# A change to a kernel

A Trainium2 kernel in Tile. Each change is traced through the code before it is run; then its result is given, and at the end why.

## The inputs

From the reference program:

~~~python
D_MODEL = 2048
BATCH = 1
SEQ = 256
DEPTH = 1
MEM_LEN = 256
RMS_EPS = 1e-6
MLSTM_HEADS = 4
MLSTM_WIDTH = D_MODEL // 2
MLSTM_V_DIM = MLSTM_WIDTH // MLSTM_HEADS
MLSTM_QK_DIM = MLSTM_V_DIM // 2
MLSTM_QK_WIDTH = MLSTM_HEADS * MLSTM_QK_DIM
MLSTM_CHUNK = 64
GATE_SOFTCAP = 15.0
RWKV_WIDTH = D_MODEL // 2
RWKV_HEAD = 64
RWKV_HEADS = RWKV_WIDTH // RWKV_HEAD
RWKV_DECAY_RANK = 64
RWKV_A_RANK = 64
RWKV_GATE_RANK = 160
RWKV_GN_EPS = 64e-5
MLSTM_COLS = (MLSTM_QK_WIDTH, MLSTM_QK_WIDTH, MLSTM_WIDTH, MLSTM_WIDTH, MLSTM_HEADS, MLSTM_HEADS)
RWKV_COLS = (RWKV_WIDTH, RWKV_WIDTH, RWKV_WIDTH, RWKV_DECAY_RANK, RWKV_A_RANK, RWKV_GATE_RANK)
MLSTM_TOTAL = sum(MLSTM_COLS)
RWKV_TOTAL = sum(RWKV_COLS)
GATE_TOTAL = 2 * D_MODEL
IN_COLS = MLSTM_TOTAL + RWKV_TOTAL + GATE_TOTAL
XATTN_HEADS = 4
XATTN_HEAD_DIM = 128
XATTN_WIDTH = XATTN_HEADS * XATTN_HEAD_DIM
D_FF = 4 * D_MODEL
CONV_WIDTH = 3
kernel_name = "hybrid_mlstm_rwkv7_gated_xattn_convffn"
~~~

The reference program's inputs, by name, type and shape:

~~~text
x: float32 [1, 256, 2048]
mem: float32 [1, 256, 2048]
mix_pre_norm: float32 [1, 2048]
w_in: float32 [1, 2048, 10536]
mlstm_b_i: float32 [1, 4]
mlstm_b_f: float32 [1, 4]
mlstm_head_norm: float32 [1, 1024]
rwkv_mu: float32 [1, 3360]
rwkv_w0: float32 [1, 1024]
rwkv_w_up: float32 [1, 64, 1024]
rwkv_a0: float32 [1, 1024]
rwkv_a_up: float32 [1, 64, 1024]
rwkv_g_up: float32 [1, 160, 1024]
rwkv_k_k: float32 [1, 1024]
rwkv_k_a: float32 [1, 1024]
rwkv_r_k: float32 [1, 16, 64]
rwkv_ln_g: float32 [1, 1024]
rwkv_ln_b: float32 [1, 1024]
w_branch_a: float32 [1, 1024, 2048]
w_branch_b: float32 [1, 1024, 2048]
w_mix_out: float32 [1, 2048, 2048]
mix_post_norm: float32 [1, 2048]
xattn_pre_norm: float32 [1, 2048]
mem_norm: float32 [1, 2048]
xattn_wq: float32 [1, 2048, 512]
xattn_wkv: float32 [1, 2048, 1024]
xattn_wo: float32 [1, 512, 2048]
xattn_post_norm: float32 [1, 2048]
ffn_pre_norm: float32 [1, 2048]
ffn_w_up: float32 [1, 2048, 16384]
ffn_conv_w: float32 [1, 3, 16384]
ffn_conv_b: float32 [1, 16384]
ffn_w_down: float32 [1, 8192, 2048]
ffn_post_norm: float32 [1, 2048]
~~~

## The kernel

This version passes the check below. Parts that the changes do not touch are left out, as marked.

~~~python
import math
from contextlib import ExitStack
import numpy as np
import concourse.bass as bass
import concourse.tile as tile
from concourse import mybir
F32 = mybir.dt.float32
F32R = mybir.dt.float32r
AF = mybir.ActivationFunctionType
ALU = mybir.AluOpType
AX = mybir.AxisListType
P = 128
D = 2048
S = 256
KD = D // P
EPS = 1e-6
GN_EPS = 64e-5
CAP = 15.0
DECAY = -math.exp(-0.5)
DFF = 8192
_COLS = [
    ("mixg", 16), ("xg", 16), ("mg", 16), ("fg", 16), ("hn", 8), ("mu", 27),
# ... lines 23 to 25 left out
PC = {}
# ... lines 27 to 30 left out
NPAR = _o
_CC = [("id", 128), ("sm", 64), ("im", 64), ("bd", 64)]
CC = {}
# ... lines 34 to 37 left out
NCON = _o
class Meter:
    def __init__(self, eng, fixed, per):
        self.eng, self.fixed, self.per, self.spent = eng, fixed, per, 0.0
    def __getattr__(self, name):
        f = getattr(self.eng, name)
        if name == "dma_start":
            return f
        def call(out, *a, **k):
            n = 1
            for w in out.shape[1:]:
                n *= w
            self.spent += self.fixed + self.per * n
            return f(out, *a, **k)
        return call
class Spread:
    RATE_D, RATE_A, CAP = 640.0, 820.0, 1200.0
    def __init__(self, act, dve):
        self.act, self.dve = act, dve
        self.bulk, self.back, self.chains = [], [], []
        self.cd = self.ca = 0.0
        self.tick = 0
    def _piece(self, s):
        d0, a0 = self.dve.spent, self.act.spent
        try:
            next(s["gen"])
        except StopIteration:
            s["done"] = True
        self.cd -= self.dve.spent - d0
        self.ca -= self.act.spent - a0
        if s["done"]:
            for l in (self.bulk, self.back, self.chains):
                if s in l:
                    l.remove(s)
    def add(self, gen, chain=0, phase=0, back=False, ahead_of=None, free=False):
        s = {"gen": gen, "done": False, "gap": chain, "next": self.tick + phase, "free": free}
        if ahead_of in self.back:
            self.back.insert(self.back.index(ahead_of), s)
        else:
            (self.chains if chain else self.back if back else self.bulk).append(s)
        return s
    def half(self):
# ... lines 80 to 82 left out
        for s in self.bulk[:1] + self.back[:2]:
            if self.cd > 0 and self.ca > 0 and not s["done"]:
                had = self.cd, self.ca
                self._piece(s)
# ... lines 87 to 92 left out
    def until(self, s, ready):
        while not ready():
            self._piece(s)
    def patience(self, s, n):
        for _ in range(n):
            if s["done"]:
                break
            yield
        self.need(s)
    def need(self, s):
        while s and not s["done"]:
            if s in self.bulk:
                self._piece(self.bulk[0])
            elif s in self.back:
                self._piece(self.back[0])
            else:
                self._piece(s)
def layer(tc, d, dbg=None):
    with ExitStack() as ctx:
        ctx.enter_context(tc.manual_schedule())
        _layer(ctx, tc, tc.nc, d, dbg or (lambda n, t: None))
def _layer(ctx, tc, nc, d, dbg):
# ... lines 115 to 117 left out
    cp = ctx.enter_context(tc.tile_pool(name="cp", bufs=1))
    wp = ctx.enter_context(tc.tile_pool(name="wp", bufs=4))
    mp = ctx.enter_context(tc.tile_pool(name="mp", bufs=1))
    pp = ctx.enter_context(tc.tile_pool(name="pp", bufs=4, space=bass.MemoryType.PSUM))
    def U(name, shape=None, dt=F32):
        return mp.tile(shape or [P, 8, S], dt, tag="U", bufs=7, name=name)
    def T2(name, shape=None, dt=F32):
        return mp.tile(shape or [P, 2, S], dt, tag="T2", bufs=6, name=name)
    def big(name, shape=None, dt=F32):
        return mp.tile(shape or [P, KD, S], dt, tag="big", bufs=2, name=name)
    def hT(name):
        return mp.tile([P, KD, S], F32R, tag="hT", bufs=2, name=name)
    def C(name, tag, shape=None, dt=F32):
        return mp.tile(shape or [P, S], dt, tag=tag, bufs=1, name=name)
    def small(name, shape, bufs=2):
        return mp.tile(shape, F32, tag="sm_" + name, bufs=bufs, name=name)
    def acc(name, shape=None):
        return pp.tile(shape or [P, 512], F32, tag="acc", bufs=4, name=name)
    def aux(name, shape=None):
        return pp.tile(shape or [P, 512], F32, tag="aux", bufs=4, name=name)
    def mm(out, lhsT, rhs, start=True, stop=True):
        pe.matmul(out, lhsT, rhs, start=start, stop=stop, skip_group_check=True)
    def keep_warm(n):
        q = aux("warm", [P, P])
        for _ in range(n):
            mm(q, ones.broadcast_to((P, P)), ones.broadcast_to((P, P)))
    x0 = [U("x0"), U("x1")]
    xq = [x0[c // 4][:, c % 4 * 2:c % 4 * 2 + 2] for c in range(8)]
    par = cp.tile([P, NPAR], F32, name="par")
    act.dma_start(par[:, 0:16], d["par"][:, 0:16])
    con = cp.tile([P, NCON], F32, name="con")
    up = C("up", "bg0", [P, 1024])
    def pcol(n, i=0, w=1):
        return par[:, PC[n] + i:PC[n] + i + w]
    def ccol(n, w, o=0):
        return con[:, CC[n] + o:CC[n] + o + w]
    ident = ccol("id", 128)
    E2 = [slice(0, 64), slice(64, 128)]
    mhalf = cp.tile([P, 16], F32, name="mhalf")
# ... lines 157 to 159 left out
    ones = cp.tile([P, 1], F32, name="ones")
    pool.memset(ones, 1.0)
    bones = cp.tile([P, P], F32R, name="bones")
# ... lines 163 to 167 left out
    seg = C("seg", "m1")
    pool.memset(seg, 1.0)
    pool.memset(seg[:, 0:S:64], 0.0)
    om = cp.tile([P, 27], F32, name="om")
    oka = cp.tile([P, 8], F32, name="oka")
    def rstd_of(out, ss, n, eps=EPS):
        v = small("var", [P, 8])[:, 0:out.shape[1]]
        dve.tensor_scalar(v, ss, 1.0 / n, eps, op0=ALU.mult, op1=ALU.add)
        pool.tensor_tensor(out, v, mhalf[:, 0:out.shape[1]], op=ALU.pow)
    def tables(name):
        nc.scalar.preload_act_table_set(name)
        act.spent += 1280.0
    def split(hi, lo, src):
        act.copy(hi, src)
        dve.tensor_sub(lo, src, hi)
    def split_gain(hi, lo, src, g):
        act.activation(hi, src, AF.Identity, scale=g)
        dve.scalar_tensor_tensor(lo, src, g, hi, op0=ALU.mult, op1=ALU.subtract)
    def bc(ap, n):
        return ap.unsqueeze(1).broadcast_to((ap.shape[0], n, ap.shape[1]))
    class Stat:
        def __init__(self, name, tag="ysb1", sq="au"):
            self.name, self.tag, self.sq = name, tag, sq
            self.rc = cp.tile([P, 2], F32, name=name + "_c")
            self.n = 0
            self.done = False
        def start(self):
            self.acc = C(self.name, self.tag, [P, 2, S])
        def square(self):
            return C("sq", f"{self.sq}{self.n % 2}", [P, 2, S])
        def add(self, src):
            if self.n == 0:
                self.start()
                act.activation(self.acc, src, AF.Square)
            else:
                q = self.square()
                act.activation(q, src, AF.Square)
                dve.tensor_add(self.acc, self.acc, q)
            self.n += 1
        def fold(self):
            dve.tensor_add(self.acc[:, 0], self.acc[:, 0], self.acc[:, 1])
        def ones_of(self, vs, start=False, stop=False):
            if start:
                self.q = aux("stb", [P, S])
            for i, v in enumerate(vs):
                mm(self.q, ones.broadcast_to((P, P)), v, start=start and i == 0, stop=stop and i + 1 == len(vs))
        def last(self):
            self.rb = cp.tile([P, S], F32, tag="strb", bufs=1, name=self.name + "_b")
            act.activation(self.rb, self.q, AF.Ln, scale=1.0 / D, bias=epsc)
            act.activation(self.rb, self.rb, AF.Exp, scale=-0.5)
            self.done = True
        def column(self):
            q = aux("st", [P, 2])
            for t in range(2):
                mm(q[:, t:t + 1], self.acc[:, 0, t * P:(t + 1) * P], ones, start=(t == 0))
            rstd_of(self.rc, q, D)
            self.done = True
        def row(self):
            q = aux("stb", [P, S])
            for t in range(2):
                mm(q[:, t * P:(t + 1) * P], self.rc[:, t:t + 1].broadcast_to((P, P)), ident)
            return q
        def column_of_sums(self, n=1):
            self.fold()
            for _ in range(n):
                yield
            self.column()
            self.done = False
            for _ in range(n):
                yield
            self.done = True
        def early_column(self):
            self.fold()
            for _ in range(5):
                yield
            self.column()
        def finish(self, n=2):
            yield from self.column_of_sums(n)
            self.rb = cp.tile([P, S], F32, tag="strb", bufs=1, name=self.name + "_b")
            dve.tensor_copy(self.rb, self.row())
            yield
    blocks = []
    def block(kind, srcs, xs, evac, before=None, cols=512, pool_=None, pre=None, bankwise=False, tail=0):
        blocks.append(dict(kind=kind, srcs=srcs, xs=xs, evac=evac, before=before, cols=cols,
                           pool=pool_ or acc, pre=pre, task=None, bankwise=bankwise, tail=tail))
        return blocks[-1]
    KICK = {16: 0, 26: 1, 32: 0, 52: 1, 60: 0, 104: 0, 108: 0, 111: 0, 116: 0, 117: 1, 120: 1, 134: 0, 140: 0, 144: 1,
            159: 1, 168: 0, 215: 0, 218: 1, 235: 0, 242: 0, 256: 0, 280: 1}
    class Feed:
        def __init__(self, order):
            self.kind = [k for k, s in order]
            self.src = [s for k, s in order]
            self.raw, self.st, self.nd, self.ns, self.nl = {}, {}, 0, 0, 0
            self.sm = [big(f"w0{i}", [P, 4, 2, 512]) for i in range(2)]
        def begin(self):
            r = self.raw[0] = self.sm[0][:, 0]
            for j in range(2):
                sp.dma_start(xq[0][:, j], d["x"][:, j])
                act.dma_start(r[:, j], self.src[0][:, j])
            act.dma_start(par[:, 16:NPAR], d["par"][:, 16:NPAR])
            act.activation(mhalf[:, 0:1], mhalf[:, 0:1], AF.Copy)
            self.nd = 1
        def dma(self, upto):
            while self.nd <= min(upto, len(self.src) - 1):
                s = self.src[self.nd]
                if self.nd < 8:
                    r = self.sm[self.nd // 4][:, self.nd % 4]
                else:
                    r = wp.tile(list(s.shape), F32, tag="raw", bufs=4, name="raw")
                sp.dma_start(r, s)
                self.raw[self.nd] = r
                self.nd += 1
        def staged(self, name, r, i):
            k, c = r.shape[1:]
            kick = KICK.get(i)
            e = -(-c // 64) * 64
            o = 0 if c >= 512 and self.kind[i] == "tm" else 16
            if kick is not None:
                o, e = (24, e + 24) if kick == 0 else (o, e + 8)
            w = wp.tile([P, 1024 + 128], F32R, tag=name, bufs=4, name=name)
            return w[:, o:o + k * e].rearrange("p (k c) -> p k c", k=k)[:, :, 0:c]
        def hi(self, upto):
            while self.ns <= min(upto, len(self.src) - 1):
                self.dma(self.ns)
                r = self.raw[self.ns]
                wh = self.staged("wh", r, self.ns)
                nc.scalar.copy(wh, r)
                self.st[self.ns] = [wh, None]
                self.ns += 1
        def first(self):
            r, wh, wl = self.raw.pop(0), self.staged("wh", self.src[0], 0), self.staged("wl", self.src[0], 0)
            nc.vector.tensor_copy(wh[:, 0], r[:, 0])
            for kj in range(2):
                x_split(0, kj)
                if kj:
                    nc.scalar.copy(wh[:, 1], r[:, 1])
                nc.vector.tensor_sub(wl[:, kj], r[:, kj], wh[:, kj])
            self.st[0] = [wh, wl]
            self.ns = self.nl = 1
        def lo(self, upto):
            self.hi(upto)
            while self.nl <= min(upto, len(self.src) - 1):
                r = self.raw.pop(self.nl)
                wl = self.staged("wl", r, self.nl)
                nc.vector.tensor_sub(wl, r, self.st[self.nl][0])
                self.st[self.nl][1] = wl
                self.nl += 1
    def halves(banks, wx, first, last, g):
        wh, wl, xh, xl = wx
        c = slice(g * S, (g + 1) * S)
        for t in range(2):
            o, r = banks[g][:, t], slice(t * P, t * P + P)
            mm(o, xh[:, r], wh[:, c], start=(first and t == 0), stop=False)
            mm(o, xl[:, r], wh[:, c], start=False, stop=False)
            mm(o, xh[:, r], wl[:, c], start=False, stop=last)
    def tm_products(o, t, c, wx, first, last):
        wh, wl, xh, xl = wx
        t = slice(t // P * P, t // P * P + P)
        c = slice(c, c + o.shape[1])
        mm(o, xh[:, t], wh[:, c], start=first, stop=False)
        mm(o, xl[:, t], wh[:, c], start=False, stop=False)
        mm(o, xh[:, t], wl[:, c], start=False, stop=last)
    def visits():
        out = []
        for b in blocks:
# ... lines 333 to 337 left out
            elif b is entry[0]:
                out += [(v, c, c + 1) for c in range(n) for v in entry]
            elif b is not entry[1]:
                out.append((b, 0, n))
        return out
    def run():
# ... lines 344 to 351 left out
        for b, c0, c1 in order:
            if c0 == 0:
                if len(pend) >= 2 and b["pool"] is acc:
                    side.need(pend[-2])
                if b["before"]:
# ... lines 357 to 359 left out
                for _ in range(n):
                    if b["pool"] is acc:
                        if len(ring) >= 4:
                            side.need(ring[-4]["task"])
# ... lines 364 to 366 left out
                if b["bankwise"]:
                    b["apart"] = aux("fm", [P, S])
            banks, nm, k = b["banks"], b["cols"] // P, b["k"]
            nk = sum(s.shape[1] for s in b["srcs"])
# ... lines 371 to 375 left out
            for ci, s in enumerate(srcs):
# ... lines 377 to 383 left out
                feed.dma(i + 6)
                wh, wl = feed.st.pop(i)
                for kj in range(s.shape[1]):
                    xh, xl = b["xs"](k) if kj else ahead
                    first, last = k == 0, k == nk - 1
                    if b["kind"] == "fm":
                        steps = []
                        for m in range(nm):
                            o = banks[m // 2][:, m % 2]
                            a, c = wh[:, kj, m * P:(m + 1) * P], wl[:, kj, m * P:(m + 1) * P]
                            steps.append([(o, a, xh, first and m % 2 == 0, False), (o, c, xh, False, last),
                                          (o, a, xl, False, False)])
                        if first and entry and b is entry[0]:
# ... lines 397 to 404 left out
                    elif b is xv:
                        for g in range(2):
                            halves(banks, (wh[:, kj], wl[:, kj], xh, xl), first, last, g)
                    else:
                        for g, o in enumerate(banks):
                            n = o.shape[1]
                            tm_products(o, g * P * n // b["cols"], g * n % b["cols"], (wh[:, kj], wl[:, kj], xh, xl),
                                        first, last)
                            if len(banks) == 4 and g == 1:
                                side.half()
# ... lines 415 to 419 left out
            if nt:
# ... lines 421 to 423 left out
                for s in tail:
                    w = feed.st.pop(i)
                    for kj in range(s.shape[1]):
                        steps.append((w[0][:, kj], w[1][:, kj]) + tuple(ahead[len(steps)]))
# ... lines 428 to 430 left out
                for g, o in enumerate(banks):
# ... lines 432 to 440 left out
                    else:
# ... lines 442 to 444 left out
                        for ti, (si, m) in enumerate(turns):
# ... lines 446 to 448 left out
                            c = slice((g * 2 + m) * P, (g * 2 + m + 1) * P)
                            q = b["apart"] if g and m else o[:, m]
                            mm(q, wh[:, c], xh, start=ti == 0 or (bool(g and m) and si == 0), stop=False)
                            mm(q, wh[:, c], xl, start=False, stop=False)
# ... lines 453 to 467 left out
    def W(name, blk):
        return [d[name][blk, c] for c in range(d[name].shape[1])]
    hh, hl = hT("hh"), hT("hl")
    xs0 = lambda k: (hh[:, k], hl[:, k])
    st0 = Stat("st0")
    def x_split(c, j):
        split_gain(hh[:, c * 2 + j], hl[:, c * 2 + j], xq[c][:, j], pcol("mixg", c * 2 + j))
    def x_piece(c):
        for j in range(2):
            x_split(c, j)
    def x_load(c):
        sp.dma_start(xq[c], d["x"][:, c * 2:c * 2 + 2])
# ... lines 480 to 493 left out
    def pre_sm(ci, feed):
        if ci == 0:
            sp.dma_start(up[0:64], d["w_up"])
        if ci == 1:
            sp.dma_start(up[64:128], d["a_up"])
    M, tasks = {}, {}
    flip = [0]
    def PR():
        flip[0] += 1
        if flip[0] % 2:
            M["pr"] = C("pr", "bg1", [P, 2, 2, S])
        return M["pr"][:, 1 - flip[0] % 2]
    def shiftmix(out, pr, mi, rows=slice(0, P)):
        act.activation(out[rows], pr[rows], AF.Copy, scale=om[rows, mi:mi + 1])
        dve.scalar_tensor_tensor(out[rows, 1:S], pr[rows, 0:S - 1], pcol("mu", mi)[rows], out[rows, 1:S],
                                 op0=ALU.mult, op1=ALU.add)
    def statistic():
        dve.tensor_scalar(om, pcol("mu", 0, 27), -1.0, 1.0, op0=ALU.mult, op1=ALU.add)
        dve.tensor_scalar(oka, pcol("ka", 0, 8), -1.0, 1.0, op0=ALU.mult, op1=ALU.add)
        for c in (6, 7):
            st0.add(xq[c])
            yield
        yield from st0.finish(3)
    def sm_evac(ps):
        s1, s2 = T2("smw"), C("smr", "mt1", [P, 2, 96])
        pool.memset(s2, 0.0)
        for t in range(2):
# ... lines 521 to 524 left out
        for _ in range(3):
# ... lines 526 to 530 left out
        for t in range(2):
            pe.transpose(p2[0:96, t * P:(t + 1) * P], s2[:, t], ident)
        wa, gl = C("wa", "m0"), T2("gl")
        gl0, gl1 = gl[:, 0], gl[:, 1]
        shiftmix(wa, pr[:, 0], 24)
# ... lines 536 to 538 left out
        R = [T2("rows") for _ in range(4)]
# ... lines 540 to 543 left out
        act.activation(wa[0:64], wa[0:64], AF.Tanh)
        tasks["smr"] = side.add(sm_rest(wa, gl0, gl1), back=True)
        yield
    def sm_rest(wa, gl0, gl1):
# ... lines 548 to 560 left out
        for _ in range(4):
# ... lines 562 to 580 left out
    cols = cp.tile([P, 8, 4], F32, name="cols")
    enm = cp.tile([P, 2, 4], F32, name="enm")
    IS, YQ, YF = 6, 2, 2
    CI = {(0, 0): 0, (0, 1): 1, (0, 2): 2, (0, 3): 3, (1, 2): 4, (1, 3): 5}
    id4 = cp.tile([4, 4], F32R, name="id4")
    def gates():
        act.copy(id4, con[0:4, 0:4])
        RT = M["rows"]
        R = [RT[i // 2][0:4, i % 2] for i in range(8)]
# ... lines 590 to 634 left out
        for _ in range(4):
# ... lines 636 to 648 left out
        for _ in range(4):
# ... lines 650 to 671 left out
    pce = cp.tile([P, 8, 4], F32, name="pce")
    def r_evac(hf):
        def gen(ps):
            if hf == 0:
                yield from statistic()
                M["rr"] = U("rr")
            for g in range(2):
                pr = PR()
                dve.tensor_mul(pr, ps[g], bc(st0.rb, 2))
                yield
                for j in range(2):
                    p = hf * 4 + g * 2 + j
                    shiftmix(M["rr"][:, p], pr[:, j], p)
                yield
# ... lines 686 to 707 left out
        KR, BK, at, lw, rr = M["KR"], M["BK"], M["at"], M["lw"], M["rr"]
# ... lines 709 to 754 left out
    def head_sums(name, v):
        h, l = T2("hsh", dt=F32R), T2("hsl", dt=F32R)
        yield
        split(h, l, v)
        for _ in range(4):
            yield
        q = aux(name, [P, 2, S])
        for j in range(2):
            mm(q[:, j], bones, h[:, j], stop=False)
            mm(q[:, j], bones, l[:, j], start=False)
        return q
    def inverses():
        yield from side.patience(tasks["k"], 60)
        KR, BK = M["KR"], M["BK"]
        flat = lambda v: v.rearrange("p a b -> p (a b)")
        L = C("L", "au0", [P, 32, 32])
# ... lines 771 to 786 left out
        A = C("A", "au1", [P, 32, 32])
# ... lines 788 to 807 left out
    def start_rwkv():
        if M.get("inv") and ("v", 0) in M and ("v", 1) in M and "r" not in tasks:
            tasks["r"] = side.add(rwkv(), chain=GAP, phase=4)
# ... lines 811 to 835 left out
    def bonus(hf):
        yield from side.patience(tasks["k"], 60)
        M["bv"] = M["vT"]
        for g in range(2):
            p0 = hf * 4 + g * 2
            q = yield from head_sums("bon", M["rr"][:, p0:p0 + 2])
            dve.tensor_mul(M["bv"][:, p0:p0 + 2], q, M["vT"][:, p0:p0 + 2])
            yield
    T = [cp.tile([P, 4, 64], F32, name=f"T{hf}") for hf in range(2)]
    GAP = 3
    def rwkv():
# ... lines 847 to 850 left out
        H = range(2)
# ... lines 852 to 856 left out
        au = [C("au", f"au{hf}", [P, 2, 2, 4, 64]) for hf in H]
# ... lines 858 to 862 left out
        def gram(c, hf):
            qs = [aux("gram", [P, 4, 128]) for _ in H]
            for j in range(4):
                for e in H:
                    mm(qs[e][:, j], flat(BK[E2[e], hf * 4 + j, c]), flat(KR[E2[e], hf * 4 + j, c]))
            def evac():
                for e in H:
                    dve.tensor_mul(ab[hf][:, e], qs[e][:, :, 0:64], bc(sm, 4))
                    dve.tensor_mul(gr[hf][c % 2][:, e], qs[e][:, :, 64:128], bc(im, 4))
            return evac
        def turn(q, c, hf, js):
            for j in js:
                pe.transpose(q[:, j - js[0]], flat(BK[:, hf * 4 + j, c]), ident)
        def inverse(c, hf, k):
            return cmt[:, k, :, hf * 16 + c * 4:hf * 16 + c * 4 + 4].rearrange("p s j -> p j s")
        def diagonal(c):
            for hf in H:
                dve.tensor_copy(m0[:, hf], inverse(c, hf, 0))
        def transposed(c):
            for hf in H:
                dve.tensor_mul(mt[hf].rearrange("p j (b s) -> p j b s", b=2),
                               inverse(c, hf, 1).unsqueeze(2).broadcast_to((P, 4, 2, 32)), bd)
        def values(c):
            for hf in H:
                v = vt[E2[c % 2], c // 2, hf * 512:(hf + 1) * 512].rearrange("p (j e v) -> p e j v", j=4, e=2)
                for e in H:
                    act.copy(uv[hf][E2[1 - e], e], v[:, e])
        def carried(c):
            for hf in H:
                for e in H:
                    act.copy(ab[hf][E2[e], e], KR[E2[e], hf * 4:hf * 4 + 4, c, 0])
                    act.copy(uv[hf][E2[e], e], T[hf][E2[e]])
        def quarter(name, c, js, more):
            q = aux(name, [P, 512])
            if more:
                turn(q[:, 256:512].rearrange("p (j t) -> p j t", j=2), c, 1, js)
            return q, q[:, 0:256].rearrange("p (h j s) -> p h j s", h=2, j=4)
        def level1(q, v, more):
            for hf, j, e in heads:
                mm(v[quart[1][e], hf, j], ab[hf][quart[0][e], e, j, 32:64], m0[quart[0][e], hf, j])
            def evac():
                act.copy(m1[quart[1][0]], v[quart[1][0]])
                dve.tensor_copy(m1[quart[1][1]], v[quart[1][1]])
                if more:
                    act.copy(flat(bkt[1][:, 0:2]), q[:, 256:512])
            return evac
# ... lines 909 to 915 left out
        yield
        level1(*quarter("lv1", 0, (0, 1), True), True)()
        yield
        for c in range(4):
# ... lines 920 to 945 left out
            if c == 2:
                yield from turned(0, ysb_done)
                yield
            q = aux("U", [P, 2, 4, 64])
# ... lines 950 to 1000 left out
            if c % 2:
                ysb_done = ysb
                yield from norm(ysb, [gr[hf][1].rearrange("p e j t -> p (e j) t") for hf in H])
        yield from turned(1, ysb)
        tasks["hb"] = side.add(hb_split(), back=True)
    def norm(ysb, sqs):
        for hf, y in enumerate(ysb):
# ... lines 1008 to 1036 left out
    def q_evac(i):
        def gen(ps):
            if i == 0:
                yield from side.patience(tasks["k"], 12)
                M["qk"] = U("qk")
            qk = M["qk"]
            for g in range(2):
                o = qk[:, i * 4 + g * 2:i * 4 + g * 2 + 2]
                if i == 0:
                    dve.tensor_mul(o, ps[g], bc(st0.rb, 2))
                else:
                    dve.scalar_tensor_tensor(o, ps[g], 128 ** -0.5, bc(st0.rb, 2), op0=ALU.mult, op1=ALU.mult)
                yield
            if i == 1:
# ... lines 1051 to 1061 left out
    def vm_evac(n):
        def gen(ps):
            if n == 0:
                M["vm"] = U("vm", [P, 2, 1024])
            for t in range(2):
                act.activation(M["vm"][:, t, n * 512:(n + 1) * 512], ps[t], AF.Copy, scale=st0.rc[:, t:t + 1])
            yield
        return gen
    def o_evac(n):
        def gen(ps):
            if n == 0:
                side.need(tasks["bon", 1])
                M["so"] = U("so", [P, 2, 1024])
            for t in range(2):
                act.activation(M["so"][:, t, n * 512:(n + 1) * 512], ps[t], AF.Sigmoid, scale=st0.rc[:, t:t + 1])
            yield
            if n == 1:
                tasks["ml"] = side.add(mlstm(), chain=6)
        return gen
    def need_ha():
        side.need(o1["task"])
        side.need(tasks["ml"])
    def mlstm():
        pw, vm, so = M["pw"], M["vm"], M["so"]
        M["pws"] = T2("pws")
        dve.tensor_add(M["pws"].rearrange("p a b -> p (a b)").rearrange("p (h q) -> p h q", h=4),
                        pw[:, :, 128:256], pw[:, :, 256:384])
        for t in range(2):
# ... lines 1090 to 1107 left out
            for h in range(4):
                if h % 2 == 0:
                    jk = T2("jk")
                act.activation(jk[:, h % 2], qn[h // 2][:, h % 2], AF.Square, scale=rd[:, h:h + 1],
                               accum_out=ssh[:, h:h + 1])
# ... lines 1113 to 1131 left out
    def hb_split():
        need_ha()
        gl0, gl1 = M["gl"]
        gup = [C("gup", f"au{i}", [P, 2, 512]) for i in range(2)]
        for i, w in enumerate(gup):
            sp.dma_start(w[:, 0], d["g_up"][0:128, i * 512:i * 512 + 512])
            sp.dma_start(w[0:32, 1], d["g_up"][128:160, i * 512:i * 512 + 512])
        hb = [U(f"hb{i}", dt=F32R) for i in range(2)]
        M["hb"] = hb
        gs, g3 = T2("gs", dt=F32R), C("g3", "m0", dt=F32R)
        split(gs[:, 0], gs[:, 1], gl0)
        act.copy(g3[0:32], gl1[0:32])
# ... lines 1144 to 1170 left out
    def gate_evac(i, cb):
        def gen(ps):
            sg = [T2("sg") for _ in range(2)]
            M["sg", i, cb] = sg
            for g in range(2):
                dve.tensor_mul(sg[g], ps[g], bc(st0.rb, 2))
                act.activation(sg[g], sg[g], AF.Sigmoid)
                yield
        return gen
# ... lines 1180 to 1190 left out
                    dve.tensor_mul(pa, ps[g], sg[g])
                else:
                    dve.tensor_mul(sg[g], ps[g], sg[g])
                    dve.tensor_add(sg[g], sg[g], pa)
                    split(M["mg"][0][:, s2], M["mg"][1][:, s2], sg[g])
                yield
        return gen
    def y_evac(b, st, key, gname):
        def gen(ps):
            if b == 0:
                M[key] = [U("z0"), U("z1")]
            z = M[key][b // 2]
            def carry(g, js=(0, 1), src=None):
                for j in js:
                    m = (b % 2) * 4 + g * 2 + j
                    act.activation(z[:, m], ps[g][:, j] if src is None else src, AF.Copy, scale=pcol(gname, b * 4 + g * 2 + j))
            for g in range(2):
                st.add(ps[g])
                carry(g)
                yield
            if b == 3:
                yield from st.column_of_sums()
        return gen
    def y_last(b, st, key, gname):
        def carry(src, m):
            act.activation(M[key][b // 2][:, (b % 2) * 4 + m], src, AF.Copy, scale=pcol(gname, b * 4 + m))
        def after(ps):
            st.add(ps[0])
            st.fold()
        def mid(ps):
            M["sql"] = C("sql", "bg0", [P, 2, S])
            act.activation(M["sql"][:, 0], ps[1][:, 0], AF.Square)
            for j in range(2):
                carry(ps[0][:, j], j)
            st.ones_of((st.acc[:, 0], M["sql"][:, 0]), start=True)
        def gen(ps):
            end = xo3["apart"]
            act.activation(M["sql"][:, 1], end, AF.Square)
            st.ones_of((M["sql"][:, 1],), stop=True)
            carry(ps[1][:, 0], 2)
            st.last()
            yield
            carry(end, 3)
            yield
        return after, mid, gen
    def part(v, k2):
        return v[k2 // 4][:, (k2 % 4) * 2:(k2 % 4) * 2 + 2]
    class Residual:
        def __init__(self, st, key, st2, hi, lo, gname, early):
            self.a = (st, key, hi, lo, gname)
            self.early, self.stats = early, None
            self.st2, self.ready = st2, 0
            self.task = side.add(self.run(), chain=2 if early else 0)
        def run(self):
            st, key, hi, lo, gname = self.a
            z, xr = M[key], M["xr"]
            for _ in range(10):
                if st.done:
                    break
                yield
            while not st.done:
                side._piece(side.bulk[0])
            if self.early:
                rb = st.row()
            else:
                rb = st.rb
                keep_warm(5)
            def parts(i, js=(0, 1)):
                for j in js:
                    k = i * 2 + j
                    act.activation(hi[:, k], part(xr, i)[:, j], AF.Identity, scale=pcol(gname, k))
                for j in js:
                    k = i * 2 + j
                    dve.scalar_tensor_tensor(lo[:, k], part(xr, i)[:, j], pcol(gname, k), hi[:, k],
                                             op0=ALU.mult, op1=ALU.subtract)
                self.ready = i + 1
            def scale(i):
                dve.tensor_mul(part(z, i), part(z, i), bc(rb, 2))
            def add(i):
                dve.tensor_add(part(xr, i), part(xr, i), part(z, i))
            if self.early:
                yield
            a, x = part(z, 0), part(xr, 0)
            for j in range(2):
                dve.tensor_mul(a[:, j], a[:, j], rb)
                dve.tensor_add(x[:, j], x[:, j], a[:, j])
            if self.early:
                scale(1)
                parts(0)
# ... lines 1280 to 1283 left out
            for i in range(1, 8):
                if i == 1:
                    add(1)
                if i < 7:
                    scale(i + 1)
                    add(i + 1)
                parts(i)
                if i == 1 and not self.early:
                    side.more()
                if self.early:
                    self.st2.add(part(xr, i - 1))
                    if i == 7:
                        self.st2.add(part(xr, 7))
                        self.stats = side.add(self.st2.early_column(), chain=1, free=True)
                elif i == 6:
                    self.stats = side.add(self.squares(), chain=1)
                yield
        def squares(self):
            for i in range(8):
                self.st2.add(part(M["xr"], i))
                yield
            for _ in range(2):
                yield
            yield from self.st2.finish(2)
        def wait(self, n):
            for _ in range(n):
                if self.stats and self.stats["done"]:
                    break
                yield
            side.need(self.task)
            side.need(self.stats)
        def tile(self, k):
            n = min(k // 2 + (3 if self.early else 2), 8)
            side.until(self.task, lambda: self.ready >= n)
            return self.a[2][:, k], self.a[3][:, k]
    block("fm", W("w_in", 0), xs0, r_evac(0), pre=pre_r0)
    block("tm", [d["w_sm"][c] for c in range(8)], xs0, sm_evac, cols=296, pre=pre_sm)
    block("fm", W("w_in", 1), xs0, r_evac(1))
    for hf in range(2):
        block("fm", W("w_in", 2 + hf), xs0, k_evac(hf))
    for hf in range(2):
        block("fm", W("w_in", 4 + hf), xs0, v_evac(hf))
    def drain_bulk():
        while side.bulk:
            side._piece(side.bulk[0])
    block("fm", W("w_in", 6), xs0, q_evac(0))
    block("fm", W("w_in", 7), xs0, q_evac(1), )
    for n in range(2):
        block("tm", W("w_in", 8 + n), xs0, vm_evac(n))
    for n in range(2):
        o1 = block("tm", W("w_in", 10 + n), xs0, o_evac(n))
    def need_hb():
        side.need(tasks["r"])
        side.need(tasks["hb"])
    sty = Stat("sty")
    stm = Stat("stm", "ysb0")
    def mem_prep():
        M["mh"], M["ml"] = hT("mh"), hT("ml")
        ts = []
        for c in range(10):
            if c % 2 == 0 and c < 8:
                ts.append(C("mem", f"bg{c // 2 % 2}", [P, 4, S]))
                sp.dma_start(ts[c // 2], d["mem"][:, c * 2:c * 2 + 4])
            if c >= 2:
                t = ts[c // 2 - 1][:, c % 2 * 2:c % 2 * 2 + 2]
                for j in range(2):
                    k = c * 2 - 4 + j
                    split_gain(M["mh"][:, k], M["ml"][:, k], t[:, j], pcol("mg", k))
                stm.add(t)
            yield
        yield from stm.finish()
    def start_mem():
        tasks["mem"] = side.add(mem_prep(), chain=3)
    def gated(i, cb, before):
        xs = lambda k: (M[("ha", "hb")[i]][0][:, k], M[("ha", "hb")[i]][1][:, k])
        return block("fm", W("w_br", i * 4 + cb), xs, br_evac(i, cb), before=before)
    AHEAD = 2
# ... lines 1361 to 1370 left out
    def load_x():
        M["xr"] = [U("xr0"), U("xr1")]
        for i in range(2):
            sp.dma_start(M["xr"][i], d["x"][:, i * 8:i * 8 + 8])
    def mo_xs(k):
        if k == 12:
            side.need(br["task"])
        return M["mg"][0][:, k], M["mg"][1][:, k]
    for b in range(4):
        block("fm", W("w_mo", b), mo_xs, y_evac(b, sty, "z1", "postg"),
              before=load_x if b == 1 else None)
    stx = Stat("stx")
    mxs = lambda k: (M["mh"][:, k], M["ml"][:, k])
    def start_res1():
        side.need(tasks["mem"])
        M["qh"] = big("qh", dt=F32R), big("ql", dt=F32R)
        M["res"] = Residual(sty, "z1", stx, M["qh"][0], M["qh"][1], "xg", True)
        tables("natural_log_exp_and_others")
    def kx_evac(ps):
        M["kT"] = [T2("kT") for _ in range(2)]
        for g in range(2):
            dve.tensor_mul(M["kT"][g], ps[g], bc(stm.rb, 2))
        yield
    def qx_evac(ps):
        M["qT"] = [T2("qT") for _ in range(2)]
        for g in range(2):
            act.copy(M["qT"][g], ps[g])
        tasks["sm"] = side.add(stagger([softmax(h) for h in range(4)]), chain=1, free=True)
        yield
    def vx_half(ps, g):
        if g == 0:
            M["xv"] = C("xv", "bg0", [P, 2, 512])
        for t in range(2):
            act.activation(M["xv"][:, t, g * S:(g + 1) * S], ps[g][:, t], AF.Copy, scale=stm.rc[:, t:t + 1])
    def vx_evac(ps):
        yield
    def stagger(gens):
        live, left = [], list(gens)
        live.append(left.pop(0))
        next(live[0])
        yield
        yield from M["res"].wait(4)
        n = 1
        while live or left:
# ... lines 1415 to 1423 left out
    def softmax(h):
        qT, kT = M["qT"], M["kT"]
        q = aux("xsc", [P, 2, S])
        for t in range(2):
            mm(q[:, t], qT[h // 2][:, h % 2, t * P:(t + 1) * P], kT[h // 2][:, h % 2])
        mx = small("mx", [P, 2], bufs=4)
        dve.tensor_reduce(mx, q, axis=AX.X, op=ALU.max)
        yield
        yield
        if h == 0:
            yield from M["res"].wait(4)
            M["spr"] = C("spr", "bg1", [P, 2, 2, S])
            M["sx"] = small("sx", [P, 2, 2], bufs=1)
            for i, sc in enumerate((128 ** -0.5, -128 ** -0.5)):
                dve.tensor_scalar(M["sx"][:, i], stx.rc, sc, None, op0=ALU.mult)
# ... lines 1439 to 1447 left out
        for _ in range(3):
# ... lines 1449 to 1453 left out
        if h % 2 == 0:
            M["pTs", h // 2] = C("pT", f"au{h // 2}", [P, 2, 2, S])
        M["pT", h] = M["pTs", h // 2][:, h % 2]
        act.copy(M["pT", h], q)
        yield
    def xo():
        M["oT"] = U("oT", [P, 2, 4, S], F32R)
        for h2 in range(2):
            q = aux("xo", [P, 2, S])
            for j in range(2):
                h = h2 * 2 + j
                for mt in range(2):
                    mm(q[:, j], M["xv"][:, mt, h * P:(h + 1) * P], M["pT", h][:, mt], start=(mt == 0), stop=(mt == 1))
            split(M["oT"][:, 0, h2 * 2:h2 * 2 + 2], M["oT"][:, 1, h2 * 2:h2 * 2 + 2], q)
            yield
    xk = block("fm", W("w_xk", 0), mxs, kx_evac, before=start_res1)
    xv = block("tm", W("w_xv", 0), mxs, vx_evac, tail=2)
    xq_ = block("fm", W("w_xq", 0), lambda k: M["res"].tile(k), qx_evac)
    st3 = Stat("st3")
    def need_o():
        side.need(tasks["sm"])
        side.need(xv["task"])
        side.need(side.add(xo()))
    for b in range(4):
        after, mid, gen = y_last(b, st3, "z2", "xpostg")
        xo3 = block("fm", W("w_xo", b), lambda k: (M["oT"][:, 0, k], M["oT"][:, 1, k]),
                    gen if b == 3 else y_evac(b, st3, "z2", "xpostg"), before=need_o if b == 0 else None, bankwise=b == 3)
        xo3["after"], xo3["mid"] = after, mid
    stf = Stat("stf")
    def start_ffn():
        M["cv"] = C("cv", "ysb0", [P, 4, P])
        act.dma_start(M["cv"], d["conv"])
        side.need(xo3["task"])
        M["res"] = Residual(st3, "z2", stf, hT("fh"), hT("fl"), "fg", False)
    M["ac"] = []
    def actile(k):
        while len(M["ac"]) <= (k // 16 if k < 32 else 2 + (k - 32) // 8):
            n = len(M["ac"])
            M["ac"].append(big("ac") if n < 2 else U("ac"))
        return M["ac"][k // 16][:, k % 16] if k < 32 else M["ac"][2 + (k - 32) // 8][:, (k - 32) % 8]
    def fu_evac(b):
        def gen(ps):
# ... lines 1496 to 1498 left out
            def base(i):
                for j in range(2):
                    f = i * 64 + b * 2 + j
                    act.activation(tt[i][j], us[i][:, j], AF.Identity, scale=cv[:, 2, f:f + 1], bias=cv[:, 3, f:f + 1])
            def taps(i):
                for j in range(2):
                    f = i * 64 + b * 2 + j
                    o, u = tt[i][j], us[i][:, j]
                    dve.scalar_tensor_tensor(o[:, 1:S], u[:, 0:S - 1], cv[:, 1, f:f + 1], o[:, 1:S],
                                             op0=ALU.mult, op1=ALU.add)
                    dve.scalar_tensor_tensor(o[:, 2:S], u[:, 0:S - 2], cv[:, 0, f:f + 1], o[:, 2:S],
                                             op0=ALU.mult, op1=ALU.add)
            if b == 0:
                yield from M["res"].wait(30)
                side.add(x_tokens(), chain=8)
            dve.tensor_mul(us[0], ps[0], bc(stf.rb, 2))
            yield
            base(0)
            dve.tensor_mul(us[1], ps[1], bc(stf.rb, 2))
            yield
            base(1)
# ... lines 1520 to 1529 left out
    def fu_xs(b):
        def xs(k):
            if b == 31 and k == 12:
                asplit(0)
                asplit(2)
            return M["res"].tile(k)
        return xs
    entry = []
    for b in range(32):
        fu = block("fm", W("w_fu", b), fu_xs(b), fu_evac(b),
              before=start_ffn if b == 0 else None, pool_=aux if b == 2 else acc)
        if b < 2:
            entry.append(fu)
    M["as"] = {}
    def asplit(k):
        if k not in M["as"]:
# ... lines 1546 to 1548 left out
            else:
                a = mp.tile([P, 1024 + 128], F32R, tag=f"au{n % 2}", bufs=1, name="as")[:, 0:1024]
# ... lines 1551 to 1571 left out
    def x_tokens():
        M["xt"] = []
        for f in range(4):
            if f % 2 == 0:
                M["xt"].append(U("xt", [P, 2, 1024]))
            for t in range(2):
                q = aux("xt", [P, 4, P])
                for j in range(4):
                    k = f * 4 + j
                    pe.transpose(q[:, j], M["xr"][k // 8][:, k % 8, t * P:(t + 1) * P], ident)
                act.copy(M["xt"][f // 2][:, t, f % 2 * 512:f % 2 * 512 + 512], q.rearrange("p a b -> p (a b)"))
                yield
    def load_gain():
        M["gain"] = mp.tile([P, D], F32, tag="hT", bufs=2, name="gain")
        sp.dma_start(M["gain"], d["fpg"].partition_broadcast(P))
    def fd_evac(n):
        def gen(ps):
            if n:
                z = mp.tile([P, 2, 1024], F32, tag="hT", bufs=2, name="z3")
# ... lines 1591 to 1593 left out
            if n == 0:
                M["ssq"], M["rco"] = small("ssq", [P, 2, 4], bufs=1), small("rco", [P, 2], bufs=1)
            ssq, rco = M["ssq"], M["rco"]
            def squares(g):
                jk = T2("jk", [P, 512])
                act.activation(jk, ps[g], AF.Square, accum_out=ssq[:, g // 2, n * 2 + g % 2:n * 2 + g % 2 + 1])
            def gain(g):
                c = slice(g % 2 * 512, g % 2 * 512 + 512)
                dve.tensor_mul(z[:, g // 2, c], ps[g], M["gain"][:, n * 1024 + c.start:n * 1024 + c.stop])
            def before_last(t):
                ss = M["sso"] = small("sso", [P, 1], bufs=2)
                dve.tensor_reduce(ss, ssq[:, t, 0:3], axis=AX.X, op=ALU.add)
                dve.tensor_scalar(ss, ss, 1.0 / D, EPS, op0=ALU.mult, op1=ALU.add)
            def finish(t):
                r = rco[:, t:t + 1]
                act.activation(r, ssq[:, t, 3:4], AF.Ln, scale=1.0 / D, bias=M["sso"])
                act.activation(r, r, AF.Exp, scale=-0.5)
            def result(t, c):
                f = slice(c % 2 * 512, c % 2 * 512 + 512)
                x, z_ = M["xt"][c // 2][:, t, f], M["z3", c // 2][:, t, f]
                if t and c == 0:
                    diag = C("diag", "ysb0", [P, P])
                    act.activation(diag, ident, AF.Copy, scale=rco[:, t:t + 1])
                    mm(M["sum"], diag, z_, start=False)
                    act.copy(x, M["sum"])
                else:
                    dve.scalar_tensor_tensor(x, z_, rco[:, t:t + 1], x, op0=ALU.mult, op1=ALU.add)
                (act if t and c == 0 else sp).dma_start(d["out"][t, :, c * 512:c * 512 + 512], x)
# ... lines 1622 to 1630 left out
            squares(1)
            finish(0)
            gain(1)
            result(0, 0)
# ... lines 1635 to 1642 left out
            squares(3)
            finish(1)
            gain(3)
            for c in (0, 1, 2, 3):
# ... lines 1647 to 1649 left out
    for n in range(2):
        block("tm", W("w_fd", n), ax(n), fd_evac(n), cols=1024, pool_=acc if n else aux,
              tail=4 if n else 0)
    run()
    drain_bulk()
def _blocks(w, cols):
    k, n = w.shape
    kp = 1024 // cols
    return np.ascontiguousarray(w.reshape(k // (P * kp), kp, P, n // cols, cols).transpose(3, 0, 2, 1, 4))
def _ptile(v):
    return np.ascontiguousarray(v.reshape(-1, P).T)
def constants():
    con = np.zeros((P, NCON), np.float32)
    i = np.arange(P)
    con[:, CC["id"]:CC["id"] + 128] = np.eye(P)
    j = np.arange(64)
    con[:, CC["sm"]:CC["sm"] + 64] = (i % 64)[:, None] < j[None]
    con[:, CC["im"]:CC["im"] + 64] = (i % 64)[:, None] <= j[None]
    con[:, CC["bd"]:CC["bd"] + 64] = (i % 64)[:, None] // 32 == j[None] // 32
    return con
# ... lines 1670 to 1676 left out
    def put(n, v, rows=P):
        par[:rows, PC[n]:PC[n] + v.shape[1]] = v
# ... lines 1679 to 1718 left out
def kernel(**inputs):
    import concourse.bacc as bacc
    from concourse.bass_utils import run_bass_kernel_spmd
    arrays = {f"in_{k}_dram": np.ascontiguousarray(v) for k, v in prepare(inputs).items()}
    nc = bacc.Bacc("TRN2", target_bir_lowering=False, num_devices=1, dynamic_dma_scratch_size=2048)
    d = {k[3:-5]: nc.dram_tensor(k, v.shape, mybir.dt.from_np(v.dtype), kind="ExternalInput").ap()
         for k, v in arrays.items()}
    d["out"] = nc.dram_tensor("out_0_dram", (2, P, D), F32, kind="ExternalOutput").ap()
    with tile.TileContext(nc) as tc:
        layer(tc, d)
    r = run_bass_kernel_spmd(nc, [arrays], core_ids=[0])
    return np.asarray(r.results[0]["out_0_dram"]).reshape(1, S, D)
~~~

## The check

Each version is built for the chip and then run in the instruction-level simulator with its race detector on. The run must end, and the outputs must be finite and agree with the reference within bounds. A version can fail by a data race, a semaphore race, a deadlock, NaN or inf, wrong values, a read of memory that it has not written, or a refusal by the build. The simulator fills memory that was never written with NaN and refuses most reads of bytes that still belong to an earlier tile. Tile gives a tile its slot at its first write; tiles of one tag take their slots in the order in which the code first writes them, while other ready work may be reordered; a deadlock over slots is found when the kernel is built.

## Change 1, to the kernel above

~~~diff
--- before.py
+++ after.py
@@ -241,6 +241,14 @@
             for _ in range(5):
                 yield
             self.column()
+        def finish_row(self, n=2):
+            self.fold()
+            for _ in range(n):
+                yield
+            self.ones_of((self.acc[:, 0],), start=True, stop=True)
+            yield
+            self.last()
+            yield
         def finish(self, n=2):
             yield from self.column_of_sums(n)
             self.rb = cp.tile([P, S], F32, tag="strb", bufs=1, name=self.name + "_b")
@@ -1209,7 +1217,7 @@
                 carry(g)
                 yield
             if b == 3:
-                yield from st.column_of_sums()
+                yield from st.finish_row()
         return gen
     def y_last(b, st, key, gname):
         def carry(src, m):
@@ -1250,10 +1258,8 @@
                 yield
             while not st.done:
                 side._piece(side.bulk[0])
-            if self.early:
-                rb = st.row()
-            else:
-                rb = st.rb
+            rb = st.rb
+            if not self.early:
                 keep_warm(5)
             def parts(i, js=(0, 1)):
                 for j in js:
@@ -1304,7 +1310,7 @@
                 yield
             for _ in range(2):
                 yield
-            yield from self.st2.finish(2)
+            yield from self.st2.finish_row()
         def wait(self, n):
             for _ in range(n):
                 if self.stats and self.stats["done"]:
~~~

### Trace

1. The hunks in order.
- Hunk 1 adds `Stat.finish_row`. It folds `self.acc`, yields `n` times, and calls `ones_of` into an aux PSUM tile [128, 256] fp32 named "stb". It yields, then calls `last()`, which takes a new `[P, S]` tile from `cp` under tag "strb", bufs=1, and writes it by Ln and Exp on ACT.
- Hunk 2: `y_evac` at b == 3 ends with `st.finish_row()` instead of `column_of_sums()`.
- Hunk 3: `Residual.run` always takes `rb = st.rb`. The early case no longer builds a PSUM row with `st.row()`. `keep_warm(5)` stays with the non-early case.
- Hunk 4: `squares` ends with `finish_row()` instead of `finish(2)`, so `st2.rc` is no longer written there.

2. Which statistics are affected? `y_evac` is built with `sty` for the four w_mo blocks. For `st3`, the b == 3 block takes `gen` from `y_last`, so y_evac's b == 3 branch runs for `sty` only. `squares` runs only when `early` is False, which is the second Residual, with st2 = `stf`. `stx` keeps `early_column`, so `stx.rc`, read in softmax, is still written.

3. Is `rc` missed anywhere? The `sty.rc` reader was `st.row()`, now gone for it. For `stf`, the printed reader is `bc(stf.rb, 2)` in `fu_evac`; part of `fu_evac` is left out and is not guessed at. No printed line reads `stf.rc`.

4. Is the arithmetic the same? `ones_of((self.acc[:, 0],), start=True, stop=True)` issues `mm(self.q, ones.broadcast_to((P, P)), v, start=True, stop=True)`: K=128, M=128, N=256, 1 KiB per partition, inside a 2 KiB bank. Every output row holds the column sums over partitions. `last()` computes exp(-0.5 * ln(q/2048 + eps)), which is the reciprocal root. ScalarE may read PSUM, and the output is fp32 in SBUF. `epsc` is defined in lines left out, and `last()` already used it for `st3`. The fold adds halves 0 and 1 into `acc[:, 0]` before the matmul. The values are right.

5. Does `done` rise too soon? `last()` sets it after emitting both activations, and `self.rb` is bound before. `while not st.done` then guards `rb = st.rb`. Names and data exist in that order.

6. Does the aux tile survive the yield? `self.q` is written, then read one piece later. The ring has four aux slots, and a tile that needs its slot waits for the ACT read, which is emitted one piece later. Other tasks may emit aux tiles between, but each has a short life. No failure shows here.

7. Now the slot of "strb". It has one buffer, `bufs=1`, shared by every `Stat`'s `_b` tile. Before the change its tiles were `st0_b`, `stm_b` (from `stm.finish()`), `st3_b` (from `last()`) and `stf_b`. `sty` had none: its row lived in PSUM. Now `sty_b` is a fifth. Where does its life fall beside that of `stm_b`?

8. Life of `stm_b`. It is written by `dve.tensor_copy(self.rb, self.row())` at the end of `mem_prep`. Its reader is in `kx_evac`: `dve.tensor_mul(M["kT"][g], ps[g], bc(stm.rb, 2))`. The write is emitted no later than `start_res1`, whose first line is `side.need(tasks["mem"])` and which is the `before` of block xk. The read is emitted after xk's matmuls are issued.

9. Life of `sty_b`. It is written in the evacuation of w_mo block 3. It is read by the Residual created in `start_res1`, through `dve.tensor_mul(a[:, j], a[:, j], rb)` and `scale(i)` up to i = 7. That block is the one before xk. Its evacuation is what `Residual.run` forces with `side._piece(side.bulk[0])`, so it sits in the bulk list. The line adding it is in the left-out part of `run`, but `need` and `half` both work on the head of bulk (`self.bulk[:1]`, `self.bulk[0]`). Hence `kx_evac`, queued behind it, cannot start before `finish_row` has emitted its Ln and Exp.

10. Case A: `stm_b` is first written before `sty_b`. Then the Ln into `sty_b` must wait until `stm_b` is released, that is, until both `kx_evac` multiplies have run. Those need all of xk's products. What is queued between? On DVE, the Residual runs with chain=2 while xk proceeds, and after at most 10 waits it forces `sty` done. Its first multiply by `rb` waits for the Ln and Exp. If it stands before `kx_evac` in DVE's FIFO, the cycle is: DVE multiply -> ACT Exp -> release of `stm_b` -> DVE `kx_evac` multiply behind the first.

11. Question: could `kx_evac` be emitted before the Residual's first multiply, so that the DVE cycle opens? ACT gives a second one. The blocked Ln is at the head of ACT's queue, whose order `tc.manual_schedule()` fixes as written. Each later weight chunk needs `nc.scalar.copy(wh, r)` on that same queue before its matmul. xk has 16 k tiles, and the evacuation of w_mo 3 is spread over its matmul stream, with weights staged only some chunks ahead; the exact lead is in left-out lines. Also, xq_'s `tile(k)` calls `side.until(self.task, ...)`, which emits Residual pieces whatever the bulk does, and these need `rb`. The DVE order of step 10 is the usual one, since xk's evacuation follows all its products.

12. Case B: `sty_b` is first written before `stm_b`. Then `tensor_copy` into `stm_b` waits for the release of `sty_b`, whose readers are the Residual's DVE multiplies. `side.need(tasks["mem"])` precedes `M["res"] = Residual(...)`, so this copy is ahead of every such multiply on DVE. It waits for instructions behind it in its own queue. That is a cycle too.

13. Could manual scheduling or the slot logic dissolve this? The lives of `sty_b` and `stm_b` overlap around xk: one waits for the Residual, the other for `kx_evac`. With a single slot neither order of first writes separates them: by steps 10 and 11 `stm_b` first ends in a cycle, and by step 12 `sty_b` first does.

14. The other user of `finish_row`, `stf_b`. `st3_b` is last read by `scale(7)`, emitted at i = 6 before `self.stats` is added, and `squares` gives eight pieces before `finish_row`. `st3_b` therefore ends first, and this handover is sound.

15. Forecast. Values, shapes and PSUM use hold. The fault is the single "strb" slot: the new `sty_b` overlaps `stm_b` in time, and either order of first writes makes instructions wait on later ones in the same queue. It is met when slots are assigned, before any run, so the build should find a deadlock.

Verdict before the run: it deadlocks (chance of passing: 4 in 100).

### Result

The version deadlocked.

~~~text
DeadlockException: Deadlock detected!
Tile sty_b_8754 (needed by I-8755, InstActivation from kernel.py::51) is waiting for a slot of tag 'strb' of pool 'cp' (bufs=1); all of that tag's slots are held by stm_b_8227.
Tile raw_8800 (needed by I-8801, InstDMACopy from kernel.py::285) is waiting for a slot of tag 'raw' (without tag= or offset=, a tile's tag is its name) of pool 'wp' (bufs=4); all of that tag's slots are held by raw_8660, raw_8695, raw_8726, raw_8761.
If the tiles on a line above must be live at the same time, raise bufs= for their tag or give some of them another tag.
  line 1733, in kernel: with tile.TileContext(nc) as tc:
~~~

## Trying a fix

Step 10 (Case A) found this fault: `sty_b_8754`, needed by I-8755, waits for `strb` (bufs=1), held by `stm_b_8227`. `raw_8800`, needed by I-8801, is likely a consequence. `sty_b` needs another home; `ysb0`, in printed lines, is idle between `stm`'s sums and `cv`.

~~~diff
--- before.py
+++ after.py
@@ -213,5 +213,8 @@
                 mm(self.q, ones.broadcast_to((P, P)), v, start=start and i == 0, stop=stop and i + 1 == len(vs))
         def last(self):
-            self.rb = cp.tile([P, S], F32, tag="strb", bufs=1, name=self.name + "_b")
+            if self is sty:
+                self.rb = C("sty_b", "ysb0")
+            else:
+                self.rb = cp.tile([P, S], F32, tag="strb", bufs=1, name=self.name + "_b")
             act.activation(self.rb, self.q, AF.Ln, scale=1.0 / D, bias=epsc)
             act.activation(self.rb, self.rb, AF.Exp, scale=-0.5)
~~~

The message shows `stm_b` written before `sty_b`, so the reads of `stm`'s sums in `ysb0` already stand ahead of the new Ln. `need_o` completes the first Residual before `start_ffn` writes `cv` there. The tile is smaller than the slot's other users, so no space is added. The risks are a left-out user of `ysb0` and a left-out reader of `sty.rc` or `stf.rc`; both seem unlikely. Chance of passing: 86 in 100.

The patched version passed the check.

The pass bears out the single `strb` slot as the fault. The patch cures it: `sty_b` takes `ysb0`, and the SBUF row stays. It does not isolate the `raw` line. "The tile is smaller than the slot's other users" is false: `diag`, `[P, P]`, is smaller still. No space is added, because `stm`'s sums already need `[P, 2, S]`. That left-out lines held no conflicting reader or user was a guess, now uncontradicted. The pass settles nothing about a chip.

## Why change 1 failed

The rule, from the message: a `bufs=1` tag gives its slot to a new tile only when the old one is released. Here the release of `stm_b` needs its reader in `kx_evac`, which comes after xk's products.

In the passing kernel the `sty` row came from `st.row()` in an aux PSUM tile, so no `sty_b` stood in `strb` beside `stm_b`.

On a chip. The build stops while the instructions are being ordered, so no program exists and nothing reaches a chip.

The trace in hindsight. The forecast was right. Steps 7 to 11 decided it: the fifth "strb" tile overlaps `stm_b`. The message settles the order as case A of step 10 (`stm_b` holds, `sty_b` waits). Its `raw` line fits step 11's ACT route, while step 10's DVE cycle is not named. Case B of step 12 is not run. Step 14 is false in one count: "`squares` gives eight pieces before `finish_row`"; eight yields in the loop plus two in `for _ in range(2)` make ten, and its conclusion stands: `stf_b` still takes `strb` in the patched version, which passed. Steps 9 and 11 rested partly on left-out lines of `run`, for the bulk placement and the weight lead.

To carry over. When a change moves a value from its own PSUM tile to a shared `bufs=1` tag, list every tile of that tag and check that the previous one's last reader does not depend on work queued behind the new tile's first write.
